# A change to a kernel

A Trainium2 kernel in raw Bass. Each change is traced through the code before it is run; then its result is given, and at the end why.

## The inputs

From the reference program:

~~~python
D_MODEL = 1024
BATCH = 1
SEQ = 1024
DEPTH = 2
DEC_BATCH = 8
DEC_SEQ = 8
PAST_LEN = 1024
PAGE_SIZE = 128
N_EVEN = (DEPTH + 1) // 2
N_ODD = DEPTH // 2
PLE_DIM = 256
D_FF = 4 * D_MODEL
HG_WIDTH = D_MODEL // 2
HG_HEADS = 4
HG_DK = HG_WIDTH // HG_HEADS
HG_DV = HG_DK
HG_CHUNK = 64
DA_WIDTH = D_MODEL - HG_WIDTH
DA_HEADS = 4
DA_DV = DA_WIDTH // DA_HEADS
DA_DH = DA_DV // 2
DA_QK = DA_HEADS * 2 * DA_DH
Q_BLOCK = 128
IN_SPLITS = [HG_WIDTH, 2 * HG_WIDTH, 3 * HG_WIDTH, 4 * HG_WIDTH,
             4 * HG_WIDTH + DA_QK, 4 * HG_WIDTH + 2 * DA_QK]
IN_COLS = 4 * HG_WIDTH + 2 * DA_QK + DA_WIDTH
RW_HEAD = 64
RW_HEADS = D_MODEL // RW_HEAD
RW_DECAY_LORA = 64
RW_A_LORA = 64
RW_V_LORA = 32
RW_GATE_LORA = 160
ALPHA = (2.0 * DEPTH) ** 0.25
BETA = (8.0 * DEPTH) ** -0.25
LN_EPS = 1e-5
RMS_EPS = 1e-6
GN_EPS = 64e-5
F_MIN = 1e-30
NEG_BIG = -1e30
kernel_name = 'hybrid_hgrn2_diffattn_rwkv7_step'
~~~

The reference program's inputs, by name, type and shape:

~~~text
x_prompt: float32 [1, 1024, 1024]
x_sample: float32 [8, 8, 1024]
cache_k: float32 [1, 80, 128, 4, 2, 64]
cache_v: float32 [1, 80, 128, 4, 128]
state_hgrn: float32 [1, 8, 4, 128, 128]
state_wkv: float32 [1, 8, 16, 64, 64]
state_shift: float32 [1, 8, 1024]
page_table: int32 [8, 8]
p_prompt: float32 [2, 1, 1024, 256]
p_sample: float32 [2, 8, 8, 256]
w_in_even: float32 [1, 1024, 3584]
w_out_even: float32 [1, 1024, 1024]
hg_lb_logits: float32 [1, 512]
hg_norm_g: float32 [1, 128]
da_lam_q1: float32 [1, 64]
da_lam_k1: float32 [1, 64]
da_lam_q2: float32 [1, 64]
da_lam_k2: float32 [1, 64]
da_norm_g: float32 [1, 128]
rw_mix: float32 [1, 6, 1024]
rw_w_r: float32 [1, 1024, 1024]
rw_w_k: float32 [1, 1024, 1024]
rw_w_v: float32 [1, 1024, 1024]
rw_w_o: float32 [1, 1024, 1024]
rw_w0: float32 [1, 1024]
rw_w1: float32 [1, 1024, 64]
rw_w2: float32 [1, 64, 1024]
rw_a0: float32 [1, 1024]
rw_a1: float32 [1, 1024, 64]
rw_a2: float32 [1, 64, 1024]
rw_v0: float32 [0, 1024]
rw_v1: float32 [0, 1024, 32]
rw_v2: float32 [0, 32, 1024]
rw_g1: float32 [1, 1024, 160]
rw_g2: float32 [1, 160, 1024]
rw_k_k: float32 [1, 1024]
rw_k_a: float32 [1, 1024]
rw_r_k: float32 [1, 16, 64]
rw_lnx_g: float32 [1, 1024]
rw_lnx_b: float32 [1, 1024]
ln1_g: float32 [2, 1024]
ln1_b: float32 [2, 1024]
ln2_g: float32 [2, 1024]
ln2_b: float32 [2, 1024]
mlp_up: float32 [2, 1024, 4096]
mlp_down: float32 [2, 4096, 1024]
ple_proj: float32 [2, 256, 1024]
ple_gate: float32 [2, 1024, 1024]
~~~

## The kernel

This version passes the check below. Parts that the changes do not touch are left out, as marked.

~~~python
import math
from contextlib import ExitStack
import concourse.bass as bass
from concourse import mybir
F32 = mybir.dt.float32
F32R = mybir.dt.float32r
BF16 = mybir.dt.bfloat16
I32 = mybir.dt.int32
ALU = mybir.AluOpType
ACT = mybir.ActivationFunctionType
AX = mybir.AxisListType
P = 128
D = 1024
KT = D // P
TP = 1024
NSEQ, LSEQ = 8, 8
TS = NSEQ * LSEQ
T = TP + TS
BLKS = TP // P
HEADS = 4
FF = 4 * D
PLE = 256
PAGES = 8
PAGE = 128
ALPHA = 4.0 ** 0.25
LAM_INIT = 0.8 - 0.6
SPANS = [(0, 512), (512, 512), (1024, TS)]
CUTS = [(0, 364), (364, 364), (728, 360)]
SLOTS = 6
BANK = 512
NEG = -1e30
LEVELS = 7
KV_SLOTS = 5
CH = 64
NCH = TP // CH
RWL = 6
STAGES = {
# ... lines 38 to 43 left out
def before(stage, count):
    total = 0
    for name, sizes in STAGES.items():
        if name == stage:
            return total
        total += count(name, *sizes)
def in_slot(stage, slot, units):
    slots = SLOTS if stage == "in" else 2
    return len(range(slot, units, slots)) if slot < slots else 0
def unit(stage, i, u):
    _, _, per = STAGES[stage]
    slots = SLOTS if stage == "in" else 2
    slot = u % slots
    base = before(stage, lambda s, t, j, n: t * in_slot(s, slot, n))
    return slot, i * in_slot(stage, slot, per) + (base + u // slots)
def job(stage, i, j):
    _, per, _ = STAGES[stage]
    q = j % 2
    in_trip = len(range(q, per, 2))
    base = before(stage, lambda s, t, n, u: t * len(range(q, n, 2)))
    return q, i * in_trip + (base + j // 2), i * per + (before(stage, lambda s, t, n, u: t * n) + j)
def halved(stage, i, j):
    _, per, _ = STAGES[stage]
    base = before(stage, lambda s, t, n, u: 0 if s in ("in", "lora") else t * n)
    return i * per + (base + j)
SPLITS = ("out", "norm0", "norm1", "pt0", "r", "k", "v", "rout", "norm2", "norm3", "pt1")
def split_base(name):
    return sum(2 if n.startswith("pt") else KT for n in SPLITS[:SPLITS.index(name)])
def p1_at(lv, h):
    return 3 * lv + h + 2 if lv < 3 else 2 * lv + h + 4
def x_at(lv, h):
    return 3 * lv + h - 1 if lv < 3 else 2 * lv + h + 1
def trunk_program(nc, a, o):
    with ExitStack() as ctx:
        def sb(name, cols, dt=F32, rows=P):
            return ctx.enter_context(nc.sbuf_tensor(name, [rows, cols], dt))
        def sem(name):
            return ctx.enter_context(nc.semaphore(name))
        xa = sb("xa", KT * T)
        with ExitStack() as views:
            x_hi, x_lo, h_hi, h_lo = (views.enter_context(nc.sbuf_tensor(n, [P, KT * T], F32R))
                                      for n in ("x_hi", "x_lo", "h_hi", "h_lo"))
            wparts = views.enter_context(nc.sbuf_tensor("wparts", [P, SLOTS * 1024], F32R))
        big = sb("big", 32 * T)
        ring = sb("ring", SLOTS * 1024)
# ... lines 89 to 102 left out
        lora2 = sb("lora2", 3 * P)
        pages = ctx.enter_context(nc.sbuf_tensor("pages", [1, NSEQ * PAGES], I32))
        ps = ctx.enter_context(nc.psum_tensor("ps", [P, 8 * BANK], F32))
        EPS_LN, EPS_RMS, EPS_GN, TEN_LN2, NLAM, LAMC = (cst[:, n:n + 1] for n in range(6))
        def xs(t, k, lo=0, n=T):
            return t[:, k * T + lo:k * T + lo + n]
        def blocks(t, width=P):
            return t[:, 0:BLKS * width].rearrange("p (n c) -> p n c", c=width)
        def carve(start, sizes, of=None):
            of = big if of is None else of
            got, at = {}, start
            for name, cols in sizes:
                got[name] = of[:, at:at + cols]
                at += cols
            return got
# ... lines 118 to 146 left out
        rows4 = [big[:, (28 + n) * T:(29 + n) * T] for n in range(4)]
        w = carve(8 * T, [("KK", T), ("R", T), ("K", T), ("SA", T), ("V", T), ("BON", T),
                          ("LW", T), ("C", T), ("EPP", T), ("EP", T), ("RN", T),
                          ("QT", T), ("BONC", T), ("ROWS3", 3 * T)])
        w.update(carve(21 * T, [("VTK", T), ("BTK", T), ("KTK", T)]))
        w.update(carve(28 * T, [("G", 17 * 256)]))
        w.update(carve(17 * T, [("SQ", T), ("GT", T)]))
# ... lines 154 to 188 left out
        (sg_ok, sg_tr, sg_rows, shift_stored, xm_ok, xm_used, lora_ok, rw_masks, rkv_land, lora2_land, g2_land, ws_land,
         rw_mm, rw_dve, rw_act, rw_tr, rw_trc, gr_done, gr_used, pool_made, akv_done, tb_ok,
         p1_done, p1_ok, x_done, x_ok, xtr_done, xtr_ok, tu_done, tu_ok, mhq_done, mhq_ok,
         rkv_used, ws_tr, ws_ok, bum_ok, st_mm, st_ok, sst_mm, y_done,
         so_tr, ev_ok, wkv_stored, gn_mm, gn_act, rw_out, y_tr, y_rows, y_stored) = (
            sem(n) for n in (
            "sg_ok sg_tr sg_rows shift_stored xm_ok xm_used lora_ok rw_masks rkv_land lora2_land g2_land ws_land "
            "rw_mm rw_dve rw_act rw_tr rw_trc gr_done gr_used pool_made akv_done tb_ok "
            "p1_done p1_ok x_done x_ok xtr_done xtr_ok tu_done tu_ok mhq_done mhq_ok "
            "rkv_used ws_tr ws_ok bum_ok st_mm st_ok sst_mm y_done "
            "sot_tr ev_ok wkv_stored gn_mm gn_act rw_out y_tr y_rows y_stored").split())
        scratch = nc.dram_tensor("rkv_scratch", [3, KT, P, T], F32, kind="Internal").ap()
        def pset(q, lo=0, n=T, r0=0, r1=P):
            return ps[r0:r1, q * 3 * BANK + lo:q * 3 * BANK + lo + n]
        def pieces(q, r0=0, r1=P):
            two = ps[r0:r1, q * 3 * BANK:(q * 3 + 2) * BANK].rearrange("p (b c) -> p b c", c=BANK)[:, :, 0:364]
            return [(two, 0, 728), (ps[r0:r1, (q * 3 + 2) * BANK:(q * 3 + 2) * BANK + 360], 728, 360)]
        def like(t, lo):
            return t if lo else t.rearrange("p (b c) -> p b c", c=364)
        def bank(b, n=BANK, lo=0, r0=0, r1=P):
            return ps[r0:r1, b * BANK + lo:b * BANK + lo + n]
        def kv_slot(n):
            s = n % KV_SLOTS
            at = s * 1024 if s < 3 else KT * T + (s - 3) * 1024
            return (e["KV"] if s < 3 else big)[:, at:at + 1024]
# ... lines 214 to 230 left out
        def _(sp):
# ... lines 232 to 247 left out
            def load_unit(stage, i, u, src, kt=KT, width=P):
                slot, used = unit(stage, i, u)
                sp.wait_ge(w_used[slot], used + 1)
                dst = ring[:, slot * 1024:slot * 1024 + kt * width].rearrange("p (k c) -> p k c", c=width)
                sp.dma_start(dst, src.rearrange("(k p) c -> p k c", p=P)).then_inc(w_land[slot], 16)
            def load_in(i, jobs):
                for j in jobs:
                    part = (0, 1, 3, 2, 4, 5, 6)[j]
                    load_unit("in", i, j, a["w_in_even"][0][:, bass.ds(i * P + part * 512, P)])
            def load_s0(i):
                if not isinstance(i, int) or i:
                    sp.wait_ge(attn_done, i)
                sp.dma_start(e["S0"].rearrange("p (b v) -> p b v", v=P),
                             a["state_hgrn"][0][:, bass.ds(i, 1)].rearrange("b a k v -> k (a b) v")
                             ).then_inc(s0_land, 16)
            def load_kv(i):
                load_pages(sp, i, 0, kv_land)
# ... lines 265 to 273 left out
            def load_square(stage, src):
                with sp.Fori(0, STAGES[stage][0]) as i:
                    for j in range(4):
                        load_unit(stage, i, j, src[:, bass.ds(i * 512 + j * P, P)])
# ... lines 278 to 283 left out
                                  a["mlp_down"][layer][bass.ds(i * 1024, 1024), j * P:(j + 1) * P])
                sp.wait_ge(ln_acc, 2 * layer + 2)
                sp.dma_start(pl["ROWS"][:, 0:BLKS * PLE].rearrange("p (n c) -> p n c", c=PLE),
                             a["p_prompt"][layer, 0].rearrange("(n p) c -> p n c", p=P)).then_inc(p_land, 16)
                sp.dma_start(pl["ROWS"][0:TS, BLKS * PLE:9 * PLE],
                             a["p_sample"][layer].rearrange("b t c -> (b t) c")).then_inc(p_land, 16)
                with sp.Fori(0, 4) as i:
                    for j in range(2):
                        cols = bass.ds(i * 256 + j * P, P)
                        load_unit(f"ple{layer}", i, 2 * j, a["ple_gate"][layer][:, cols])
                        load_unit(f"ple{layer}", i, 2 * j + 1, a["ple_proj"][layer][:, cols], kt=2)
            load_square("out", a["w_out_even"][0])
            load_mlp(0)
            sp.wait_ge(ple_ct, 2 + KT)
            load_unit("lora", 0, 0, a["rw_w1"][0], width=64)
            load_unit("lora", 0, 1, a["rw_a1"][0], width=64)
            load_unit("lora", 0, 2, a["rw_g1"][0][:, 0:P])
            load_unit("lora", 0, 3, a["rw_g1"][0][:, P:160], width=32)
            for name in "rkv":
                load_square(name, a["rw_w_" + name][0])
            def load_lora(n):
                sp.dma_start(lora2[0:64, 0:P], a["rw_w2"][0][:, bass.ds(n * P, P)]).then_inc(lora2_land, 16)
                sp.dma_start(lora2[64:P, 0:P], a["rw_a2"][0][:, bass.ds(n * P, P)]).then_inc(lora2_land, 16)
            def load_core(n):
                for m, name in ((1, "K"), (0, "R"), (2, "V")):
                    sp.dma_start(w[name], scratch[m, bass.ds(n, 1)].rearrange("a p t -> p (a t)")).then_inc(rkv_land, 16)
            def load_gate(n):
                sp.dma_start(lora2[:, P:2 * P], a["rw_g2"][0][0:P, bass.ds(n * P, P)]).then_inc(g2_land, 16)
                sp.dma_start(lora2[0:32, 2 * P:3 * P], a["rw_g2"][0][P:160, bass.ds(n * P, P)]).then_inc(g2_land, 16)
            def load_states(n):
                sp.dma_start(w["WS"].rearrange("p (b c) -> p b c", c=CH),
                             a["state_wkv"][0][:, bass.ds(n * 2, 2)].rearrange("b a v k -> (a v) b k")
                             ).then_inc(ws_land, 16)
            for n in range(4):
                sp.wait_ge(rkv_st[n], 16 + 16 * 6)
            sp.wait_ge(xm_used, 6)
            sp.wait_ge(rw_masks, 1)
            load_lora(0)
            load_core(0)
            load_states(0)
            with sp.Fori(0, KT - 1) as i:
                sp.wait_ge(rw_mm, i * 4 + 2)
                load_lora(i + 1)
                sp.wait_ge(rkv_used, i + 1)
                sp.wait_ge(pool_made, i * 3 + 2)
                load_core(i + 1)
                sp.wait_ge(ws_tr, i + 1)
                load_gate(i)
                load_states(i + 1)
            sp.wait_ge(rkv_used, KT)
            load_gate(KT - 1)
            sp.wait_ge(rw_out, KT)
            load_square("rout", a["rw_w_o"][0])
            load_mlp(1)
            for b in range(9):
                n = P if b < BLKS else TS
                dst = o["y_prompt"][0][b * P:(b + 1) * P, :] if b < BLKS else \
                    o["y_sample"].rearrange("b t c -> (b t) c")
                sp.wait_ge(y_rows, b + 1)
                sp.dma_start(dst, yout[0:n, b * D:(b + 1) * D]).then_inc(y_stored, 16)
            sp.wait_ge(y_stored, 9 * 16)
            sp.wait_ge(shift_stored, 2 * 16)
            sp.wait_ge(kv_stored, HEADS * 4 * 16)
            sp.wait_ge(hg_stored, HEADS * 2 * 16)
            sp.wait_ge(wkv_stored, KT * 2 * 16)
        @block.gpsimd
        def _(pool):
            def fill(t, value):
                pool.drain()
                pool.memset(t, value)
            def keep(t, pattern, base, cm, fill=0.0):
                pool.drain()
                pool.affine_select(out=t, in_=t, compare_op=ALU.is_ge, fill=fill, base=base,
                                   pattern=pattern, channel_multiplier=cm)
            def eye(t, n=P):
                fill(t, 1.0)
                keep(t, [[-1, n]], 0, 1)
                keep(t, [[1, n]], 0, -1)
            eye(ident[:, :])
            fill(ones[:, :], 1.0)
            fill(headones[:, :], 0.0)
            pool.drain()
            fill(headones[0:64, 0:64], 1.0)
            fill(headones[64:P, 64:P], 1.0)
            eye(ist[0:64, :], 64)
            eye(ist[64:P, :], 64)
            fill(causal[:, :], 0.0)
            keep(causal[:, :], [[-1, P]], 0, 1, NEG)
            fill(newmask[:, :], 0.0)
            for r in (0, 64):
                nm = newmask[r:r + 64, :]
                keep(nm, [[-1, 64]], 0, 1, NEG)
                keep(nm, [[8, 8], [0, 8]], 7, -1, NEG)
            for col, v in ((EPS_LN, 1e-5), (EPS_RMS, 1e-6), (EPS_GN, 64e-5), (TEN_LN2, 10 * math.log(2.0))):
                fill(col, v)
            fill(bmask, 1.0)
            for r in (0, 64):
                keep(bmask[r:r + 64], [[-8, 8]], 0, 1)
                keep(bmask[r:r + 64], [[8, 8]], 7, -1)
# ... lines 383 to 416 left out
            def norm_sums(n):
                for k in range(1, KT, 2):
                    pool.wait_ge(ln_sq, 8 * n + k + 1)
                    pool.tensor_tensor(ln[f"SQ{k}"], ln[f"SQ{k}"], ln[f"SQ{k - 1}"], ALU.add)
                    pool.drain().then_inc(ln_sqsum, 1)
# ... lines 422 to 460 left out
            def spread(dst, src):
                return pool.tensor_tensor(dst.rearrange("p (b c) -> p b c", c=CH),
                                          src.unsqueeze(1).broadcast_to([P, NSEQ, CH]),
                                          bmask.unsqueeze(2).broadcast_to([P, NSEQ, CH]), ALU.mult)
            def exponent(n):
                pool.wait_ge(rw_dve, n * 8 + 3)
                pool.tensor_tensor(w["EPP"], w["C"], w["LW"], ALU.subtract)
                pool.drain().then_inc(pool_made, 1)
            def chunks(n, p=None):
                pool.wait_ge(rw_dve, n * 8 + 8)
                if p is not None:
                    pool.wait_ge(y_done, p + 1)
                    pool.sem_inc(passed, 1)
# ... lines 474 to 478 left out
                spread(w["VM"], w["VTK"][:, 1024:1088])
                if p is not None:
                    pool.wait_ge(rw_out, p + 1)
                    pool.sem_inc(passed, 1)
                pool.tensor_scalar(w["BONC"], w["BON"], cur[:, 5:6], None, ALU.add)
                pool.drain().then_inc(pool_made, 1)
            def states(i):
                pool.wait_ge(tu_done, i * 3 + 3)
                spread(w["BTM"], w["BTK"][:, 1024:1088])
                pool.wait_ge(tu_ok, i * 3 + 3)
                spread(w["UM"], w["G"][:, 4096 + 2 * CH:4096 + 3 * CH])
                pool.drain().then_inc(bum_ok, 1)
                pool.wait_ge(ev_ok, i * 3 + 3)
                so = w["SO"].rearrange("p (b c) -> p b c", c=CH)
                pool.dma_start(o["wkv_sample"][0][:, bass.ds(i * 2, 2)].rearrange("b a v k -> (a v) b k"),
                               so[:, 0:8, :]).then_inc(wkv_stored, 16)
                pool.dma_start(o["wkv_prompt"][0, 0, bass.ds(i * 2, 2)].rearrange("a v k -> (a v) k"),
                               so[:, 8, :]).then_inc(wkv_stored, 16)
# ... lines 497 to 507 left out
        def _(act):
            def f(out, in_, func, **kw):
                return act.activation(out, in_, func, **kw)
# ... lines 511 to 521 left out
            def rsqrt_mean(dst, src, n, eps):
                f(dst, src, ACT.Ln, scale=1.0 / n, bias=eps)
                act.drain()
                return f(dst, dst, ACT.Exp, scale=-0.5)
            def by_block(dst, q):
                f(dst[:, 0:1024], pset(q, 0, 1024), ACT.Copy)
                return f(dst[0:TS, 1024:1152], pset(q, 1024, P, 0, TS), ACT.Copy)
# ... lines 529 to 533 left out
                def job_is_done(j):
                    q, used, n = job("in", i, j)
                    act.wait_ge(job_done, n + 1)
                    return q
# ... lines 538 to 616 left out
            def norm(n, src, dst, g, b):
                for k in range(KT):
                    act.wait_ge(ln_xc, 8 * n + k + 1)
                    f(ln[f"SQ{k}"], xs(src, k), ACT.Square).then_inc(ln_sq, 1)
                act.wait_ge(ln_var, n + 1)
                rsqrt_mean(ln["RSTD"], pset(1), D, EPS_LN).then_inc(ln_rstd, 1)
                for k in range(KT):
                    act.wait_ge(ln_y, 8 * n + k + 1)
                    f(xs(dst, k), xs(src, k), ACT.Identity, scale=par[:, g + k:g + k + 1],
                      bias=par[:, b + k:b + k + 1]).then_inc(ln_done, 1)
                    act.drain()
                    f(xs(x_hi if n % 2 == 0 else h_hi, k), xs(dst, k), ACT.Copy).then_inc(xhi_ok, 1)
            def split_w(stage, i, j, cols=1024):
                slot, used = unit(stage, i, j)
                act.wait_ge(w_land[slot], used * 16 + 16)
                act.wait_ge(job_done, job(stage, i, j)[2] - 1)
                f(w_hi[j % 2][:, 0:cols], ring[:, slot * 1024:slot * 1024 + cols], ACT.Copy).then_inc(whi_ok, 1)
            def square(stage):
                with act.Fori(0, 2) as i:
                    for j in range(4):
                        split_w(stage, i, j)
            def split_rhs(n, src):
                for k in range(KT):
                    f(xs((h_hi, r_hi)[n], k), xs(src, k), ACT.Copy).then_inc(xhi_ok, 1)
# ... lines 641 to 694 left out
            def evacuate(m, name, i, j):
                q, used, n = job(name, i, j)
                act.wait_ge(job_done, n + 1)
                act.wait_ge(rkv_st[j], 16 * i + 16 * (2 * m + 1))
                for src, lo, n in pieces(q):
                    last = f(like(rows4[j][:, lo:lo + n], lo), src, ACT.Copy)
                last.then_inc(job_free[q], 1)
                act.drain()
                act.dma_start(scratch[m, i * 4 + j],
                              rows4[j]).then_inc(rkv_st[j], 16)
# ... lines 705 to 718 left out
            def decay_in(n):
                act.wait_ge(rw_dve, n * 8 + 1)
                act.wait_ge(rw_mm, n * 4 + 1)
                f(w["LW"], bank(5, T), ACT.Sigmoid, bias=cur[:, 0:1]).then_inc(rw_act, 1)
            def rate_in(n):
                act.wait_ge(rw_mm, n * 4 + 2)
                f(w["SA"], bank(5, T), ACT.Sigmoid, bias=cur[:, 1:2]).then_inc(rw_act, 1)
            def key_square(n):
                act.wait_ge(rw_dve, n * 8 + 2)
                f(w["RN"], w["KK"], ACT.Square).then_inc(rw_act, 1)
            def key_log(n):
                act.wait_ge(rw_dve, n * 8 + 5)
                f(w["RN"], w["RN"], ACT.Ln)
            def exponents(n):
                f(w["RN"], w["RN"], ACT.Exp, scale=-0.5, bias=TEN_LN2).then_inc(rw_act, 1)
                act.wait_ge(pool_made, n * 3 + 1)
                f(w["EPP"], w["EPP"], ACT.Exp)
                f(w["EP"], w["C"], ACT.Exp)
                act.drain()
                f(w["C"], w["C"], ACT.Exp, scale=-1.0).then_inc(rw_act, 1)
            def centred():
                f(w["SQ"], bank(5, T), ACT.Square)
                f(w["YS"], bank(5, T), ACT.Copy).then_inc(gn_act, 1)
            def deviation(p):
                act.wait_ge(gn_mm, p * 3 + 2)
                rsqrt_mean(w["SQ"], bank(5, T), 64, EPS_GN).then_inc(gn_act, 1)
            def gate(p):
                act.wait_ge(gn_mm, p * 3 + 3)
                f(w["GT"], bank(5, T), ACT.Copy).then_inc(gn_act, 1)
            def chunks(n, p=None):
                act.wait_ge(gr_done, n * 5 + 3)
# ... lines 750 to 752 left out
                f(w["AA"][:, 2048:2112], bank(4, CH, 448), ACT.Copy).then_inc(rw_trc, 1)
                if p is not None:
                    act.wait_ge(gn_mm, p * 3 + 1)
                    centred()
                act.wait_ge(rw_tr, n * 4 + 1)
                f(w["VTK"][:, 0:1024], bank(0, 1024), ACT.Copy).then_inc(rw_trc, 1)
                act.wait_ge(rw_tr, n * 4 + 2)
                f(aa[:, :, :, 0:CH], bank(2, 1024).rearrange("p (n h c) -> p n h c", h=2, c=CH),
                  ACT.Copy).then_inc(rw_trc, 1)
                if p is not None:
                    deviation(p)
                act.wait_ge(akv_done, n + 1)
                for h in range(2):
                    f(aa[:, :, h, CH:P], bank(2 + h).rearrange("p (n c) -> p n c", c=CH), ACT.Copy)
                f(w["AA"][:, 2112:2176], bank(4, CH), ACT.Copy).then_inc(rw_trc, 1)
                if p is not None:
                    gate(p)
            def grow(i, lv, h):
                if lv < RWL - 1:
                    act.wait_ge(x_done, i * 10 + x_at(lv, h))
                    f(w["X"][:, h * 512:(h + 1) * 512], bank(2 + h), ACT.Copy).then_inc(x_ok, 1)
                act.wait_ge(xtr_done, i * 10 + (2 * lv - 1 + h))
                f(w["XT"][:, h * 512:(h + 1) * 512], bank(h), ACT.Copy).then_inc(xtr_ok, 1)
            def inverse(i, n=None):
                act.wait_ge(ws_tr, i + 1)
                f(w["ST0"], bank(5), ACT.Copy).then_inc(ws_ok, 1)
                for lv in range(1, RWL):
                    if lv < 3:
                        act.wait_ge(x_done, i * 10 + x_at(lv, -1))
                        f(w["X"][:, 1024:1088], bank(4, CH, CH), ACT.Copy)
                        f(w["XT"][:, 1024:1088], bank(4, CH, 2 * CH), ACT.Copy).then_inc(x_ok, 1)
                    grow(i, lv, 0)
                    grow(i, lv, 1)
                    if n is not None:
                        if lv == 1:
                            decay_in(n)
                        if lv == 2:
                            rate_in(n)
                            key_square(n)
                        if lv == 4:
                            key_log(n)
            def states(i, n=None):
# ... lines 795 to 797 left out
                f(g_tu[0], bank(2, 1024).rearrange("p (n m c) -> p n m c", m=2, c=CH), ACT.Copy).then_inc(tu_ok, 1)
                if n is not None:
                    exponents(n)
                for c in range(NCH):
# ... lines 802 to 812 left out
                act.wait_ge(so_tr, i * 2 + 2)
                if n is not None:
                    act.wait_ge(rw_dve, n * 8 + 8)
                f(w["SO"][:, 512:576], bank(6, CH), ACT.Copy).then_inc(ev_ok, 1)
# ... lines 817 to 829 left out
            states(KT - 1)
            act.wait_ge(gn_mm, 3 * KT - 2)
            centred()
            deviation(KT - 1)
# ... lines 834 to 848 left out
        def _(v):
            def tt(out, x, y, op):
                return v.tensor_tensor(out, x, y, op)
# ... lines 852 to 905 left out
                def halves(t, lv):
                    m, n = 1 << lv, (T if lv < 3 else TP)
                    r = t[:, 0:n].rearrange("p (n h m) -> p n h m", h=2, m=m)
                    return r[:, :, 0, :], r[:, :, 1, :], m, n // (2 * m)
# ... lines 910 to 1019 left out
            def split_w(stage, i, j, cols=1024):
                slot, used = unit(stage, i, j)
                v.wait_ge(whi_ok, halved(stage, i, j) + 1)
                tt(w_lo[j % 2][:, 0:cols], ring[:, slot * 1024:slot * 1024 + cols], w_hi[j % 2][:, 0:cols].bitcast(F32),
                   ALU.subtract).then_inc(w_used[slot], 1)
                v.drain().then_inc(wlo_ok, 1)
# ... lines 1026 to 1053 left out
                def low(k):
                    v.wait_ge(xhi_ok, split_base(f"norm{n}") + k + 1)
                    tt(xs(lo, k), xs(xa, k), xs(hi, k).bitcast(F32), ALU.subtract).then_inc(xlo_ok, 1)
# ... lines 1057 to 1062 left out
            def mlp(layer):
# ... lines 1064 to 1066 left out
                def trip(i, final):
                    v.drain().then_inc(hlo_ok, 1)
                    for j in range(1, 2 * KT + 1):
                        if j < 2 * KT:
                            split_w(stage, i, j)
                        elif not final:
                            split_w(stage, i + 1, 0)
                        t = j - 1
# ... lines 1075 to 1147 left out
                def low(k):
                    v.wait_ge(xhi_ok, split_base("rkv"[n]) + k + 1)
                    tt(xs(r_lo, k), xs(mixed[1], k), xs(r_hi, k).bitcast(F32), ALU.subtract).then_inc(xlo_ok, 1)
# ... lines 1151 to 1163 left out
            def cur_in(n, first=False):
                if not first:
                    v.wait_ge(pool_made, n * 3)
                    v.tensor_copy(cur[:, 9:10], cur[:, 4:5])
                    v.drain()
                v.tensor_copy(cur[:, 0:7].unsqueeze(2), par7[:, :, bass.ds(n, 1)])
                v.drain()
                v.tensor_scalar(cur[:, 7:8], cur[:, 3:4], -1.0, 1.0, ALU.mult, ALU.add)
                v.drain().then_inc(rw_dve, 1)
            def decay_sums(n):
                v.wait_ge(rkv_land, n * 48 + 48)
                v.tensor_scalar(w["KK"], w["K"], cur[:, 2:3], None, ALU.mult).then_inc(rw_dve, 1)
                v.wait_ge(rw_act, n * 5 + 1)
                v.tensor_scalar(w["LW"], w["LW"], -math.exp(-0.5), None, ALU.mult)
                v.drain()
                v.tensor_tensor_scan(w["C"], reset[:, :], w["LW"], 0.0, ALU.mult, ALU.add)
                v.drain().then_inc(rw_dve, 1)
            def keys(n):
                v.wait_ge(rw_act, n * 5 + 2)
                v.tensor_scalar(w["EP"], w["SA"], cur[:, 3:4], cur[:, 7:8], ALU.mult, ALU.add)
                v.drain()
                tt(w["K"], w["K"], w["EP"], ALU.mult).then_inc(rw_dve, 1)
                v.wait_ge(rw_mm, n * 4 + 3)
                v.tensor_scalar(w["RN"], bank(5, T), 1e-24, 2.0 ** 20, ALU.max, ALU.mult).then_inc(rw_dve, 1)
            def bonus_in(n):
                v.drain()
                v.wait_ge(pool_made, n * 3 + 1)
                v.scalar_tensor_tensor(out=w["LW"], in0=w["R"], scalar=cur[:, 6:7], in1=w["K"],
                                       op0=ALU.mult, op1=ALU.mult).then_inc(rw_dve, 1)
            def bonus(n):
                v.wait_ge(rw_mm, n * 4 + 4)
                tt(w["BON"], bank(5, T), w["V"], ALU.mult).then_inc(rw_dve, 1)
            def rows_a(n):
                v.drain()
                v.wait_ge(rw_act, n * 5 + 4)
                tt(w["RN"], w["KK"], w["RN"], ALU.mult)
                v.drain()
                v.wait_ge(rw_act, n * 5 + 5)
                v.scalar_tensor_tensor(out=w["KK"], in0=w["RN"], scalar=-1.0, in1=w["EPP"],
                                       op0=ALU.mult, op1=ALU.mult)
            def rows_b():
                v.drain()
                tt(w["SA"], w["RN"], w["SA"], ALU.mult)
                v.drain()
                tt(w["SA"], w["SA"], w["C"], ALU.mult)
            def rows_rk():
                v.drain()
                tt(w["R"], w["R"], w["EP"], ALU.mult)
                v.tensor_copy(small[:, 64:80], w["EP"][:, CH - 1:TP:CH])
                v.tensor_copy(small[:, 80:88], w["EP"][:, TP + 7:T:LSEQ])
                tt(w["K"], w["K"], w["C"], ALU.mult)
                v.drain().then_inc(rw_dve, 1)
            halves_ = lambda t: t.rearrange("p (n c) -> p n c", c=CH)
            g17 = w["G"].rearrange("p (n c) -> p n c", c=256)[:, :, 0:CH]
            def gram_mask(n, done, bk, at, cols):
                v.wait_ge(gr_done, n * 5 + done)
                mk, k = (smask, 2) if cols == 256 else (gmask, 4)
                tt(w["G"][:, at:at + cols].rearrange("p (n c) -> p n c", c=P),
                   bank(bk, cols).rearrange("p (n c) -> p n c", c=P),
                   mk.unsqueeze(1).broadcast_to([P, k, P]), ALU.mult).then_inc(gr_used, 1)
            def level_mask(i, lv, h):
                v.wait_ge(p1_done, i * 15 + p1_at(lv, h))
                lm = lmask[:, lv * CH:(lv + 1) * CH]
                dst = w["P1" if lv else "X"]
                if h < 0:
                    tt(dst[:, 1024:1088], bank(4, CH), lm, ALU.mult).then_inc(p1_ok, 1)
                else:
                    tt(halves_(dst[:, h * 512:(h + 1) * 512]), halves_(bank(h)),
                       lm.unsqueeze(1).broadcast_to([P, BLKS, CH]), ALU.mult).then_inc(p1_ok, 1)
            def chunks(n, p=None):
                for done, blk in ((1, 0), (2, 2), (3, 8), (4, 4), (5, 6)):
                    if blk == 8:
                        gram_mask(n, done, 4, 4096, 256)
                    else:
                        for h in range(2):
                            gram_mask(n, done, 2 * h + blk // 2 % 2, h * 2048 + blk * 256, 512)
                v.tensor_copy(small[:, 40:64], small[:, 64:88])
                v.drain()
                tt(g17, g17, ist[:, :].unsqueeze(1).broadcast_to([P, 17, CH]), ALU.add)
                v.drain().then_inc(p1_ok, 1)
                tt(halves_(w["XT"]), g17, umask.unsqueeze(1).broadcast_to([P, 17, CH]), ALU.mult)
                for h in (-1, 0, 1):
                    level_mask(n, 0, h)
                if p is not None:
                    v.wait_ge(gn_act, p * 3 + 2)
                    tt(w["YS"], w["YS"], w["SQ"], ALU.mult)
                    v.drain()
                    v.scalar_tensor_tensor(out=w["YS"], in0=w["YS"], scalar=cur[:, 9:10], in1=w["BONC"],
                                           op0=ALU.mult, op1=ALU.add)
                    v.drain()
                    v.wait_ge(gn_act, p * 3 + 3)
                    tt(xa[:, bass.ds(p * T, T)], w["YS"], w["GT"], ALU.mult).then_inc(rw_out, 1)
                v.wait_ge(rw_tr, n * 4 + 3)
                v.tensor_copy(w["BTK"][:, 0:1024], bank(5, 1024)).then_inc(tb_ok, 1)
                v.wait_ge(rw_tr, n * 4 + 4)
                v.tensor_copy(w["KTK"][:, 0:1024], bank(5, 1024)).then_inc(tb_ok, 1)
            def inverse(i, n=None):
                for lv in range(1, RWL):
                    for h in ((-1, 0, 1) if lv < 3 else (0, 1)):
                        level_mask(i, lv, h)
                    if n is not None:
                        if lv == 1:
                            cur_in(n)
                        if lv == 2:
                            decay_sums(n)
                        if lv == 3:
                            keys(n)
                        if lv == 4:
                            bonus_in(n)
            def states(i, n=None):
                v.wait_ge(tu_done, i * 3 + 3)
                v.tensor_copy(w["G"][:, 2048:4096].rearrange("p (n m r c) -> p n m r c", m=2, r=2, c=CH)[:, :, :, 0],
                              bank(0, 1024).rearrange("p (n m c) -> p n m c", m=2, c=CH)).then_inc(tu_ok, 1)
                v.wait_ge(mhq_done, i * 4 + 1)
                tt(halves_(w["MT"]), halves_(bank(2, 1024)), ist[:, :].unsqueeze(1).broadcast_to([P, NCH, CH]),
                   ALU.add).then_inc(mhq_ok, 1)
                if n is not None:
                    bonus(n)
                    rows_a(n)
                v.wait_ge(pool_made, i * 3 + 2)
                v.wait_ge(mhq_done, i * 4 + 3)
                tt(w["QT"][:, 0:TP], bank(2, 1024), w["QT"][:, 0:TP], ALU.add).then_inc(mhq_ok, 1)
                v.wait_ge(mhq_done, i * 4 + 4)
                tt(w["QT"][:, TP:T], bank(6, TS), w["QT"][:, TP:T], ALU.add)
                tt(halves_(w["MTS"]), halves_(bank(4)), ist[:, :].unsqueeze(1).broadcast_to([P, NSEQ, CH]),
                   ALU.add).then_inc(mhq_ok, 1)
                if n is not None:
                    rows_b()
                v.wait_ge(sst_mm, i + 1)
                tt(halves_(w["SN"]), halves_(bank(5)), small[:, 56:64].unsqueeze(2).broadcast_to([P, NSEQ, CH]),
                   ALU.mult).then_inc(mhq_ok, 1)
                if n is not None:
                    rows_rk()
            cur_in(0, True)
            decay_sums(0)
            keys(0)
            bonus_in(0)
            bonus(0)
            rows_a(0)
            rows_b()
            rows_rk()
            chunks(0)
            with v.Fori(0, KT - 1) as i:
                inverse(i, i + 1)
                states(i, i + 1)
# ... lines 1309 to 1312 left out
            v.tensor_copy(cur[:, 9:10], cur[:, 4:5])
            v.wait_ge(gn_act, 3 * KT - 1)
            tt(w["YS"], w["YS"], w["SQ"], ALU.mult)
            v.drain()
            v.scalar_tensor_tensor(out=w["YS"], in0=w["YS"], scalar=cur[:, 9:10], in1=w["BONC"],
                                   op0=ALU.mult, op1=ALU.add)
            v.drain()
            v.wait_ge(gn_act, 3 * KT)
            tt(w["YS"], w["YS"], w["GT"], ALU.mult).then_inc(rw_out, 1)
            residual("rout", lo8, xa, r_hi, r_lo)
# ... lines 1323 to 1330 left out
        def _(pe):
            def mm(out, lhsT, rhs, start=True, stop=True):
                return pe.matmul(out, lhsT, rhs, start=start, stop=stop, skip_group_check=True)
            def warm(b, n):
                for _ in range(n):
                    mm(bank(b, P), ones[:, :], ident[:, :])
# ... lines 1337 to 1369 left out
            def project_rows(stage, i, j, u, lhs):
                q, used, _ = job(stage, i, j)
                pe.wait_ge(job_free[q], used + 1)
                slot, before_ = unit(stage, i, u)
                pe.wait_ge(w_land[slot], before_ * 16 + 16)
                for b in range(9):
                    n = P if b < BLKS else TS
                    for k in range(KT):
                        last = mm(pset(q, b * P, P, 0, n), xs(lhs, k, b * P, n),
                                  ring[:, slot * 1024 + k * P:slot * 1024 + (k + 1) * P], k == 0, k == KT - 1)
                last.then_inc(w_used[slot], 1)
                pe.drain().then_inc(job_done, 1)
            def wide(q, lhsT, rhs, start=True, stop=True):
                for lo, n in SPANS:
                    last = mm(pset(q, lo, n), lhsT, rhs[:, lo:lo + n], start, stop)
                return last
            def rows_of(q, src):
                for b in range(9):
                    n = P if b < BLKS else TS
                    last = pe.transpose(pset(q, b * P, P, 0, n), src[:, b * P:b * P + n], ident[:, :])
                return last
# ... lines 1391 to 1447 left out
                def scores(qb):
                    if qb:
                        pe.wait_ge(probs_ok, i * 8 + qb)
                    n = (qb + 1) * P
                    for c, bk in ((0, 3), (1, 6)):
                        rows = slice(64 * c, 64 * c + 64)
                        for lo in range(0, n, BANK):
                            m = min(BANK, n - lo)
                            last = mm(bank(bk, m, lo), e["DQ"][rows, qb * P:(qb + 1) * P], e["DK"][rows, lo:lo + m])
                    last.then_inc(qk_done, 1)
# ... lines 1458 to 1477 left out
                def landed(n):
                    s = n % KV_SLOTS
                    per = len(range(s, 16, KV_SLOTS))
                    for land in (kv_land[s], kv_odd_land[s]):
                        pe.wait_ge(land, i * (64 * per) + 64 * (n // KV_SLOTS + 1))
                    return kv_slot(n)
# ... lines 1484 to 1532 left out
            def square(stage, hi, lo, read=None):
                def split(k):
                    pe.wait_ge(xlo_ok, split_base(stage) + k + 1)
                for t in range(KT):
                    dense(stage, t // 4, t % 4, hi, lo, ready=None if t else split, read=read if t == KT - 1 else None)
            def norm(n):
                pe.wait_ge(ln_acc, n + 1)
                wide(0, ones[:, :], accum).then_inc(ln_mean, 1)
                for p in range(KT // 2):
                    pe.wait_ge(ln_sqsum, 4 * n + p + 1)
                    last = wide(1, ones[:, :], ln[f"SQ{2 * p + 1}"], p == 0, p == KT // 2 - 1)
                last.then_inc(ln_var, 1)
                if n % 2:
                    pe.wait_ge(ln_done, 8 * n + 8)
            def mlp(layer):
                with pe.Fori(0, 4) as i:
                    def normed(k):
                        pe.wait_ge(xlo_ok, split_base(f"norm{2 * layer}") + k + 1)
                    def squared(k):
                        if k in (0, KT - 1):
                            pe.wait_ge(hlo_ok, i * 9 + (36 * layer + (8 if k == 0 else 9)))
# ... lines 1554 to 1595 left out
            def hold(semaphore, value):
                pe.wait_ge(semaphore, value)
                pe.sem_inc(passed, 1)
            def mm64(out, r, lhsT, rhs, start=True):
                return mm(out, lhsT[r:r + 64], rhs[r:r + 64], start, True)
            def wide5(lhsT, rhs, start=True, stop=True):
                for lo, n in SPANS:
                    last = mm(bank(5, n, lo), lhsT, rhs[:, lo:lo + n], start, stop)
                return last
            def out64(b, lo, r, n=CH):
                return bank(b, n, lo, r, r + 64)
            def at_(h, b, kind):
                return w["G"][:, (h * BLKS + b) * 256 + kind * CH:(h * BLKS + b) * 256 + (kind + 1) * CH]
            def gs_(kind):
                return at_(2, 0, kind)
            def xc(name, h, b):
                return w[name][:, h * 512 + b * CH:h * 512 + (b + 1) * CH]
            def xs_(name):
                return w[name][:, 1024:1088]
            def hc(name, h, b):
                return w[name][:, b * P + 64 * h:b * P + 64 * h + 64]
            def ch(t, b, width=CH):
                return t[:, b * width:(b + 1) * width]
            def lora_w(n):
                pe.wait_ge(lora2_land, n * 32 + 32)
                wide5(lora2[0:64, 0:P], hid_wa[0:64, :]).then_inc(rw_mm, 1)
            def lora_a(n):
                pe.wait_ge(rw_act, n * 5 + 1)
                wide5(lora2[64:P, 0:P], hid_wa[64:P, :]).then_inc(rw_mm, 1)
            def key_norm(n):
                pe.wait_ge(rw_act, n * 5 + 3)
                wide5(headones[:, :], w["RN"]).then_inc(rw_mm, 1)
            def bonus(n):
                pe.wait_ge(rw_dve, n * 8 + 6)
                wide5(headones[:, :], w["LW"]).then_inc(rw_mm, 1)
            def states_in(i):
                hold(ws_land, i * 16 + 16)
                hold(tb_ok, i * 2 + 2)
                for b in range(NSEQ):
                    for h in range(2):
                        r = 64 * h
                        last = mm64(out64(5, b * CH, r), r, ch(w["WS"], b), ident[:, r:r + 64])
                last.then_inc(ws_tr, 1)
            ar2 = big[:, 8 * T:10 * T].rearrange("p (m t) -> p m t", m=2)
            bks = (w["SA"], w["K"])
            def gram(blk):
                for m in range(2):
                    for h, q in ((0, 0), (1, 1), (0, 1), (1, 0)):
                        c, at = blk * P + q * CH, blk % 2 * 256 + m * P
                        last = mm64(out64(2 * h + blk // 2 % 2, at, 64 * q, P).rearrange("p (r t) -> p r t", r=2),
                                    64 * h, bks[m][:, c:c + CH], ar2[:, :, c:c + CH])
                return last
            def gram_sample():
                for m in range(2):
                    for r in (0, 64):
                        mm64(out64(4, m * P, r, P).rearrange("p (r t) -> p r t", r=2), r,
                             bks[m][:, TP:T], ar2[:, :, TP:T])
                for n, name in enumerate(("V", "SA", "K", "KK")):
                    for r in (0, 64):
                        last = mm64(out64(4, 256 + n * CH, r), r, w[name][:, TP:T], ident[:, r:r + 64])
                return last
            def rows_to(b0, src):
                for b in range(BLKS):
                    last = pe.transpose(bank(b0 + b // 4, P, b % 4 * P), src[:, b * P:(b + 1) * P], ident[:, :])
                return last
            def p1(lv, h):
                for b in range(BLKS):
                    for q in (0, 64):
                        last = mm64(out64(h, b * CH, q), q, at_(h, b, 0), xc("X", h, b) if lv else ist)
                last.then_inc(p1_done, 1)
            def p1_sample(lv):
                for r in (0, 64):
                    last = mm64(out64(4, 0, r), r, gs_(0), xs_("X") if lv else ist)
                last.then_inc(p1_done, 1)
            def gate(p):
                pe.wait_ge(g2_land, p * 32 + 32)
                for lo, n in SPANS:
                    mm(bank(5, n, lo), lora2[:, P:2 * P], hid_g1[:, lo:lo + n], True, False)
                    last = mm(bank(5, n, lo), lora2[0:32, 2 * P:3 * P], hid_g2[0:32, lo:lo + n], False, True)
                last.then_inc(gn_mm, 1)
            def chunks(n, p=None):
                hold(rw_dve, n * 8 + 8)
                if p is not None:
                    hold(ev_ok, p * 3 + 1)
                for blk in range(4):
                    last = gram(blk)
                    if blk % 2:
                        last.then_inc(gr_done, 1)
                if p is not None:
                    hold(ev_ok, p * 3 + 3)
                gram_sample().then_inc(gr_done, 1)
                if p is not None:
                    wide5(headcent[:, :], w["YS"]).then_inc(gn_mm, 1)
                for blk in range(4, BLKS):
                    if blk % 2 == 0:
                        hold(gr_used, n * 9 + blk - 2)
                    last = gram(blk)
                    if blk % 2:
                        last.then_inc(gr_done, 1)
                pe.wait_ge(gr_used, n * 9 + 8)
                rows_to(0, w["V"]).then_inc(rw_tr, 1)
                pe.wait_ge(gr_used, n * 9 + 9)
                rows_to(2, w["KK"]).then_inc(rw_tr, 1)
                if p is not None:
                    pe.wait_ge(gn_act, p * 3 + 1)
                    wide5(headones[:, :], w["SQ"]).then_inc(gn_mm, 1)
                hold(p1_ok, n * 16 + 1)
                hold(rw_trc, n * 4 + 2)
                p1_sample(0)
                p1(0, 0)
                p1(0, 1)
                hold(rw_trc, n * 4 + 3)
                for h in range(2):
                    for b in range(BLKS):
                        for q in (0, 64):
                            mm64(out64(2 + h, b * CH, q), q, at_(h, b, 2), hc("VTK", h, b))
                hold(p1_ok, n * 16 + 2)
                for r in (0, 64):
                    last = mm64(out64(4, 0, r), r, gs_(2), xs_("VTK"))
                last.then_inc(akv_done, 1)
                if p is not None:
                    pe.wait_ge(gn_act, p * 3 + 2)
                    gate(p)
                    pe.wait_ge(gn_act, p * 3 + 3)
                rows_to(5, w["SA"]).then_inc(rw_tr, 1)
                pe.wait_ge(tb_ok, n * 2 + 1)
                rows_to(5, w["K"]).then_inc(rw_tr, 1)
                pe.drain().then_inc(rkv_used, 1)
            def grow(i, lv, h):
                hold(p1_ok, i * 16 + (1 + p1_at(lv, h)))
                if lv < RWL - 1:
                    for b in range(BLKS):
                        for q in (0, 64):
                            last = mm64(out64(2 + h, b * CH, q), q, xc("XT", h, b), xc("P1", h, b))
                    last.then_inc(x_done, 1)
                for b in range(BLKS):
                    for q in (0, 64):
                        last = mm64(out64(h, b * CH, q), q, xc("P1", h, b), xc("XT", h, b))
                last.then_inc(xtr_done, 1)
            def grow_sample(i, lv):
                hold(p1_ok, i * 16 + (1 + p1_at(lv, -1)))
                for r in (0, 64):
                    mm64(out64(4, CH, r), r, xs_("XT"), xs_("P1"))
                for r in (0, 64):
                    last = mm64(out64(4, 2 * CH, r), r, xs_("P1"), xs_("XT"))
                last.then_inc(x_done, 1)
            def inverse(i, n=None):
                for lv in range(1, RWL):
                    if lv == 1:
                        hold(rw_trc, i * 4 + 4)
                    if lv < 3:
                        if lv == 2:
                            hold(x_ok, i * 10 + x_at(1, -1))
                        p1_sample(lv)
                    for h in range(2):
                        if lv == 1:
                            hold(p1_ok, i * 16 + (1 + p1_at(0, h)))
                        else:
                            hold(x_ok, i * 10 + x_at(lv - 1, h))
                            hold(xtr_ok, i * 10 + (2 * lv - 3 + h))
                        p1(lv, h)
                    if lv == 1:
                        states_in(i)
                    if n is not None:
                        if lv == 2:
                            lora_a(n)
                        if lv == 3:
                            key_norm(n)
                    if lv < 3:
                        grow_sample(i, lv)
                    grow(i, lv, 0)
                    if lv == 1 and n is not None:
                        pe.wait_ge(ws_ok, i + 1)
                        lora_w(n)
                    grow(i, lv, 1)
            def y_part(h, b):
                for q in range(2):
                    mm64(out64(2 + q, b * CH, 64 * h), 64 * q, hc("VTK", h, b), at_(h, b, 3), b == 0)
                for q in range(2):
                    mm64(out64(2 + q, b * CH, 64 * h), 64 * q, at_(h, b, 2), at_(h, b, 1), False)
            def y_state(c):
                for h in range(2):
                    last = mm64(out64(2 + c % 2, c // 2 * CH, 64 * h), 64 * h, ch(w["S"], c),
                                w["QT"][:, c % 2 * 512 + c // 2 * CH:c % 2 * 512 + (c // 2 + 1) * CH], False)
                return last
            def beside_scan(i, n, c):
# ... lines 1782 to 1787 left out
                elif c == 3:
                    if n is not None:
                        hold(rw_dve, n * 8 + 7)
                    hold(bum_ok, i + 1)
# ... lines 1792 to 1801 left out
                elif c == 8:
                    for r in (0, 64):
                        mm64(out64(5, 0, r, 512), r, xs_("KTK"), w["VM"])
                    for r in (0, 64):
                        mm64(out64(5, 0, r, 512), r, xs_("BTK"), w["UM"], False)
                elif c == 9:
                    for r in (0, 64):
# ... lines 1809 to 1836 left out
            def states(i, n=None):
# ... lines 1838 to 1841 left out
                for h in range(2):
# ... lines 1843 to 1847 left out
                    last.then_inc(tu_done, 1)
                if n is not None:
                    bonus(n)
                hold(tu_ok, i * 3 + 3)
                for h in range(2):
                    for b in range(BLKS):
                        for q in range(2):
                            last = mm64(out64(2 + q, b * CH, 64 * h), 64 * q, at_(h, b, 0), hc("BTK", h, b))
                last.then_inc(mhq_done, 1)
                for h in range(2):
                    for b in range(BLKS):
                        for q in range(2):
                            mm64(out64(q, b * CH, 64 * h), 64 * q, hc("KTK", h, b), hc("VTK", h, b), b == 0)
                        for q in range(2):
                            last = mm64(out64(q, b * CH, 64 * h), 64 * q, hc("BTK", h, b), at_(h, b, 2), False)
                last.then_inc(mhq_done, 1)
                hold(mhq_ok, i * 4 + 1)
# ... lines 1865 to 1888 left out
            pe.wait_ge(ev_ok, 3 * KT)
            wide5(headcent[:, :], w["YS"]).then_inc(gn_mm, 1)
            pe.wait_ge(gn_act, 3 * KT - 2)
            wide5(headones[:, :], w["SQ"]).then_inc(gn_mm, 1)
            pe.wait_ge(gn_act, 3 * KT - 1)
            gate(KT - 1)
            pe.wait_ge(rw_out, KT)
# ... lines 1896 to 1906 left out
INPUTS = ["x_prompt", "x_sample", "cache_k", "cache_v", "state_hgrn", "state_wkv", "state_shift", "page_table",
# ... lines 1908 to 1913 left out
OUTPUTS = [("y_prompt", (1, TP, D)), ("y_sample", (NSEQ, LSEQ, D)),
# ... lines 1915 to 1919 left out
def kernel(**inputs):
# ... lines 1921 to 1926 left out
    for name in INPUTS:
        v = _np.ascontiguousarray(inputs[name])
        arrays["in_" + name] = v
        ins[name] = nc.dram_tensor("in_" + name, v.shape, _mybir.dt.from_np(v.dtype), kind="ExternalInput").ap()
    for name, shape in OUTPUTS:
        outs[name] = nc.dram_tensor("out_" + name, shape, F32, kind="ExternalOutput").ap()
# ... lines 1933 to 1936 left out
~~~

## The check

Each version is built for the chip and then run in the instruction-level simulator with its race detector on. The run must end, and the outputs must be finite and agree with the reference within bounds. A version can fail by a data race, a semaphore race, a deadlock, NaN or inf, wrong values, a read of memory that it has not written, or a refusal by the build. The simulator fills memory that was never written with NaN and refuses most reads of bytes that still belong to an earlier tile.

## Change 1, to the kernel above

~~~diff
--- before.py
+++ after.py
@@ -330,7 +330,7 @@
                 sp.wait_ge(ws_tr, i + 1)
                 load_gate(i)
                 load_states(i + 1)
-            sp.wait_ge(rkv_used, KT)
+            sp.wait_ge(gn_mm, 3 * KT - 3)
             load_gate(KT - 1)
             sp.wait_ge(rw_out, KT)
             load_square("rout", a["rw_w_o"][0])
@@ -1244,6 +1244,10 @@
                 tt(halves_(w["XT"]), g17, umask.unsqueeze(1).broadcast_to([P, 17, CH]), ALU.mult)
                 for h in (-1, 0, 1):
                     level_mask(n, 0, h)
+                v.wait_ge(rw_tr, n * 4 + 3)
+                v.tensor_copy(w["BTK"][:, 0:1024], bank(5, 1024)).then_inc(tb_ok, 1)
+                v.wait_ge(rw_tr, n * 4 + 4)
+                v.tensor_copy(w["KTK"][:, 0:1024], bank(5, 1024)).then_inc(tb_ok, 1)
                 if p is not None:
                     v.wait_ge(gn_act, p * 3 + 2)
                     tt(w["YS"], w["YS"], w["SQ"], ALU.mult)
@@ -1253,10 +1257,6 @@
                     v.drain()
                     v.wait_ge(gn_act, p * 3 + 3)
                     tt(xa[:, bass.ds(p * T, T)], w["YS"], w["GT"], ALU.mult).then_inc(rw_out, 1)
-                v.wait_ge(rw_tr, n * 4 + 3)
-                v.tensor_copy(w["BTK"][:, 0:1024], bank(5, 1024)).then_inc(tb_ok, 1)
-                v.wait_ge(rw_tr, n * 4 + 4)
-                v.tensor_copy(w["KTK"][:, 0:1024], bank(5, 1024)).then_inc(tb_ok, 1)
             def inverse(i, n=None):
                 for lv in range(1, RWL):
                     for h in ((-1, 0, 1) if lv < 3 else (0, 1)):
@@ -1704,6 +1704,11 @@
                 p1_sample(0)
                 p1(0, 0)
                 p1(0, 1)
+                if p is not None:
+                    pe.wait_ge(gn_act, p * 3 + 2)
+                rows_to(5, w["SA"]).then_inc(rw_tr, 1)
+                pe.wait_ge(tb_ok, n * 2 + 1)
+                rows_to(5, w["K"]).then_inc(rw_tr, 1)
                 hold(rw_trc, n * 4 + 3)
                 for h in range(2):
                     for b in range(BLKS):
@@ -1713,14 +1718,11 @@
                 for r in (0, 64):
                     last = mm64(out64(4, 0, r), r, gs_(2), xs_("VTK"))
                 last.then_inc(akv_done, 1)
+                pe.drain().then_inc(rkv_used, 1)
                 if p is not None:
-                    pe.wait_ge(gn_act, p * 3 + 2)
+                    pe.wait_ge(tb_ok, n * 2 + 2)
                     gate(p)
                     pe.wait_ge(gn_act, p * 3 + 3)
-                rows_to(5, w["SA"]).then_inc(rw_tr, 1)
-                pe.wait_ge(tb_ok, n * 2 + 1)
-                rows_to(5, w["K"]).then_inc(rw_tr, 1)
-                pe.drain().then_inc(rkv_used, 1)
             def grow(i, lv, h):
                 hold(p1_ok, i * 16 + (1 + p1_at(lv, h)))
                 if lv < RWL - 1:
~~~

### Trace

1. The hunks in order.
 - SP tail: the wait before `load_gate(KT - 1)` changes from `rkv_used >= 8` to `gn_mm >= 3 * KT - 3` = 21.
 - DVE `chunks`: the BTK and KTK copies out of banks 5-6 (`tb_ok`) move ahead of the YS/SQ/GT work.
 - PE `chunks`: the SA and K transposes (banks 5-6, `rw_tr`) move ahead of the `rw_trc` +3 hold, with the `gn_act` p*3+2 wait in front.
 - PE `chunks`: `rkv_used` now fires before `gate(p)`. `gate(p)` gains a wait on `tb_ok` n*2+2.

2. SP tail. `gn_mm` rises three times per p: headcent (3p+1), headones (3p+2), gate (3p+3). With p=6 in `chunks(7)`, gate brings it to 21. `load_gate(7)` overwrites lora2 columns 128:384, which `gate(6)` reads. The Trainium skill's TensorE page states that matmuls start and complete in program order, so the increment on the last gate matmul covers all of them. Value 22 comes only after `ev_ok >= 24`, and `gate(7)` waits for `g2_land >= 256`, so there is no cycle. The following `rw_out >= 8` is kept.

3. Middle trips of the same load. `load_gate(i)` follows `ws_tr >= i+1`, raised by `states_in(i)` in `inverse(i)`, after `chunks(i)` ran `gate(i-1)`. For i=3, gate(2) is behind it on PE. Issuing `rkv_used` earlier does not expose lora2 there.

4. Does the earlier `rkv_used` expose K, R or V to `load_core(i+1)`? PE reads R and K in `gram`, V and KK in `rows_to`, and SA and K in the moved transposes. All precede `pe.drain().then_inc(rkv_used, 1)`. The AKV products read G and VTK; gate reads lora2 and hid_g1/hid_g2. The loads write only 9T, 10T and 12T, while SQ and GT sit at 17T and 18T. `pool_made i*3+2` is still waited on. No late reader of K, R or V appears.

5. Banks 5-6 before the SA transposes, n=1, p=0. headones writes banks 5-7, and ACT `deviation(0)` reads them with Ln, drains, and raises `gn_act` to 2 on the Exp. PE waits `gn_act >= 2` before SA, so the read is over. For n=0 there is no such wait; the last reader is DVE `bonus(0)`, which precedes `rw_dve` 8, held at the top of `chunks`.

6. Between SA, K and gate, n=1: K waits `tb_ok >= 3`, met by the BTK copy. Gate waits `tb_ok >= 4`, met by the KTK copy, so it cannot overwrite bank 5 or 6 under DVE. PE then waits `gn_act >= 3` before `inverse` uses bank 5. For n=0, `states_in` holds `tb_ok >= 2`.

7. Other banks meanwhile. ACT copies banks 2-3 until `rw_trc` +3, and AKV writes them only after that hold. Bank 4 is protected by `p1_ok` n*16+2. DVE level masks read banks 0, 1 and 4, apart from banks 5-6.

8. Deadlock, n=1. DVE passes the level masks on `p1_done`, raised before SA, then waits `rw_tr >= 7`. PE SA needs `gn_act >= 2`; ACT needs `rw_tr` 5 and 6 and `gn_mm` 1 and 2, all issued earlier on PE. DVE copies, PE transposes K, `rw_tr` is 8, and DVE copies again. PE meets `rw_trc` 7, already raised before deviation, and raises `akv_done`. ACT finishes, gate runs, `gn_act` reaches 3, and DVE raises `rw_out`. At n=7, p=6 the chain is identical: `gn_act` 20 and 21, `tb_ok` 15 and 16. Pool's `rw_out` wait blocks nothing in this chain.

9. Could ACT's `rw_tr` n*4+1 wait be misread now that +3 comes earlier? All increments come from PE in order, so a larger value still implies the earlier transposes.

10. Could BTK or KTK at 22T/23T overlay YS, now that YS is read after the copies? The carve of YS is left out, as are ACT lines 750-752 and part of Pool `chunks`. SQ (17T), GT (18T) and BONC (20T) are disjoint from them. VTK at 21T is written by ACT after `centred` fills all T columns of YS, yet YS is read later, so YS cannot lie there. Placement against 22T/23T is not printed; no printed line shows an overlap. PE's earlier-trip reads of BTK and KTK precede the new transposes on its own queue.

11. Weighing. No fault follows from printed lines. The riskiest new access is gate writing banks 5-7 behind the KTK copy, closed by `pe.wait_ge(tb_ok, n * 2 + 2)`; next is the lora2 load, closed by `gn_mm` 21. The unseen YS carve leaves some doubt. A pass is forecast.

Verdict before the run: it passes the check (chance of passing: 88 in 100).

### Result

The version passed the check. It also gave the right result on a Trainium2 chip.

## Why change 1 passed

A near version failed with a data race:

~~~text
RaceCondition: Single-core race (core 0)
WRITE(lora2) without proper synchronization with prior op WRITE(lora2) that updates g2_land to 208, but this WRITE only waited on g2_land >= 192. Both are SDMA packets (numbered per (queue, engine) ring, over the whole run, in the order their producers registered them): prior is packets on HWDGE queue of SP (qSPDynamicHW) engines 0,1,2,3,4,5,6,7,8,9,10,11,12,13,14,15 (#488 on engine 0); current is packets on HWDGE queue of SP (qSPDynamicHW) engines 0,1,2,3,4,5,6,7,8,9,10,11,12,13,14,15 (#491 on engine 0): same ring (engine 0), but no packet from #488 up to (not including) #491 carries DMB or W [cut]
[cut]
~~~

From that version to this one:

~~~diff
--- before.py
+++ after.py
@@ -331,5 +331,5 @@
                 load_gate(i)
                 load_states(i + 1)
-            sp.wait_ge(rkv_used, KT)
+            sp.wait_ge(gn_mm, 3 * KT - 3)
             load_gate(KT - 1)
             sp.wait_ge(rw_out, KT)
~~~

The fragile place is the last `load_gate(KT - 1)`, because PE now raises `rkv_used` before `gate(p)`. In `chunks(7, 6)` the eighth `rkv_used` therefore precedes `pe.wait_ge(g2_land, p * 32 + 32)`, which is 224 for p=6. With SP waiting only on `rkv_used`, PE's latest passed `g2_land` wait is the 192 of `gate(5)`.

That matches the message. `load_gate(6)` takes `g2_land` from 192 through 208 to 224, and its write that makes 208 was unordered with a later lora2 write whose knowledge stopped at 192. The later write is `load_gate(7)`. From the code, `gate(6)`'s reads of lora2 were equally exposed; the message printed does not name them.

The version shown waits `gn_mm >= 3 * KT - 3` = 21. The 21st increment is on the last matmul of `gate(6)`, after its wait for 224, so both the earlier writes and the reads are finished. The deciding rule is in the Trainium skill's DMA page: two DMAs on one queue are not ordered, and only the completion semaphore is. Before the change, `rkv_used` followed `gate(p)`, so the old SP wait carried the same guarantee. Banks 5-6 are kept safe by `pe.wait_ge(tb_ok, n * 2 + 2)` before `gate(p)`.

The trace in hindsight. The forecast was right. Step 2 decided it: three `gn_mm` increments per p give 21 at the end of `gate(6)`, and `gate(7)` needs 256. It argued only from the reads of lora2. The write against write hazard with `load_gate(6)`, which the near run reported, was not named, though the same 21 closes it through the wait for 224. Steps 5, 6 and 8 recount correctly: `tb_ok` 3 and 4 for n=1, 15 and 16 for n=7, `gn_act` 20 and 21. Step 10 rested on the left-out place of YS, and partly on inference from the passing order; the result settles that doubt for this check and for the chip run. The Pool remark in step 8 also leaned on partly printed code.

To carry over. When a completion signal is moved ahead of some work, list every wait on that signal and check whether it relied on the moved-past reads, and on the DMA landing waits inside that work, before a buffer is loaded again.
